# A change to a kernel

A Trainium2 kernel in Tile. Each change is traced through the code before it is run; then its result is given, and at the end why.

## The inputs

From the reference program:

~~~python
D_MODEL = 1024
BATCH = 1
SEQ = 256
DEPTH = 4
CTX_LEN = 256
GRID_W = 64
N_MIXERS = 3
WIDTH = D_MODEL
POOL_WINDOWS = (2, 4, 8, 16)
N_POOL_GROUPS = 4
POOL_GROUP = WIDTH // N_POOL_GROUPS
HEAD_DIM = 64
N_HEADS = WIDTH // HEAD_DIM
WIN_ROWS_MAX = 8
WIN_COLS = 16
CONV_WIDTH = 3
EPS = 1e-6
N_POOL_LAYERS = (DEPTH + 2) // 3
N_NA_LAYERS = (DEPTH + 1) // 3
N_CONV_LAYERS = DEPTH // 3
DEPTH_2 = 2
CHUNK = 64
D_HEAD = 64
QBLOCK = 128
ROPE_THETA = 10000.0
A_HEADS = 4
A_DV = 2 * D_HEAD
B_HEADS = 8
B_LOOKBACK = 8
B_BAND = (B_LOOKBACK + 1) * CHUNK
B_MAX_REL = 256
B_REL_SIZE = CHUNK + B_MAX_REL
C_HEADS = 4
C_DV = 2 * D_HEAD
N_BRANCH = 3
D_FF = 2816
A_QK = A_HEADS * 2 * D_HEAD
A_V = A_HEADS * A_DV
B_QKV = B_HEADS * D_HEAD
C_QK = C_HEADS * D_HEAD
C_V = C_HEADS * C_DV
SPLITS = (A_QK, A_QK, A_V, B_QKV, B_QKV, B_QKV, C_QK, C_QK, C_V, C_V, N_BRANCH * D_MODEL)
IN_COLS = sum(SPLITS)
_drawn_inputs = setup_inputs
def setup_inputs(seed=0):
    out = dict(first_inputs(seed))
    for name, value in second_inputs(seed + 1).items():
        if name != "x":
            out[name + "_2"] = value
    return out
def setup_inputs(seed=0):
    import zlib
    import numpy as np
    out = dict(_drawn_inputs(seed))
    spreads = {}
    factors = {'norm_g': 2.746,
     'na_rpb': 8.0,
     'conv_db': 8.0,
     'ffn1_norm_2': 3.905,
     'a_q_norm_2': 7.157,
     'a_k_norm_2': 6.998,
     'a_lambda_k1_2': 3.426,
     'a_subln_2': 13.165,
     'b_q_norm_2': 8.0,
     'b_k_norm_2': 8.0,
     'c_out_norm_2': 6.845,
     'ffn2_norm_2': 3.981,
     'b_rel_bias_2': 3.465}
    for name, (base, spread) in spreads.items():
        noise = np.random.default_rng([zlib.crc32(name.encode()), seed]).standard_normal(out[name].shape)
        drawn = base * np.exp(spread * noise) if base else spread * noise
        out[name] = __import__('jax').numpy.asarray(drawn.astype(out[name].dtype))
    for name, factor in factors.items():
        out[name] = (out[name] * factor).astype(out[name].dtype)
    return out
~~~

## The kernel

This version passes the check below. Parts that the changes do not touch are left out, as marked.

~~~python
import math
from contextlib import ExitStack
import numpy as np
import concourse.bass as bass
import concourse.tile as tile
from concourse import mybir
from concourse._compat import with_exitstack
F32 = mybir.dt.float32
F32R = mybir.dt.float32r
I32 = mybir.dt.int32
AF = mybir.ActivationFunctionType
ALU = mybir.AluOpType
AX = mybir.AxisListType
PSUM = bass.MemoryType.PSUM
P = 128
D = 1024
S = 256
KD = D // P
DEPTH = 4
DFF = 2816
KF = DFF // P
EPS = 1e-6
NEG = -1.0e30
HEAD = 64
CALL_LATE = 1
ADA_LATE = 7.0
LATE_A = 9.0
# ... lines 28 to 33 stand in the diff
MIX_A = 8.0
N_MM = 4
N_SC = 2
N_MS = 2
BK_N2 = 2
BK_N3 = 0
ST0 = 1
ST1 = 1
ST2 = 3
ST3 = 3
ST4 = 5
# ... lines 45 to 50 stand in the diff
H3 = 0.6
G1 = 3.0
G2 = 6.0
G3 = 0.4
BK_A2 = 0
BK_A3 = 2
# ... lines 57 to 74 left out
RAW_BUFS = 5
W_BUFS = 6
AHEAD = 5
def _consts():
# ... lines 79 to 92 left out
    for p in range(P):
        lo = min(max(63 - p % 64 - 8, 0), 48)
        nm[p, lo:lo + 16] = 0.0
# ... lines 96 to 113 left out
class _Unit:
    __slots__ = ("kind", "ap", "a", "b", "fn", "raw", "hi", "lo", "done")
    def __init__(self, kind, ap, a, b, fn=None):
        self.kind, self.ap, self.a, self.b, self.fn = kind, ap, a, b, fn
        self.raw = self.hi = self.lo = None
        self.done = False
@with_exitstack
def kernel_body(ctx: ExitStack, tc: tile.TileContext, I, csmall, cdec, out, stop=None):
    nc = tc.nc
    V, A, G, T = nc.vector, nc.scalar, nc.gpsimd, nc.tensor
    ctx.enter_context(tc.manual_schedule())
    per = ctx.enter_context(tc.tile_pool(name="per", bufs=1))
    wp = ctx.enter_context(tc.tile_pool(name="wp", bufs=1))
    sm = ctx.enter_context(tc.tile_pool(name="sm", bufs=2))
    psp = ctx.enter_context(tc.tile_pool(name="psp", bufs=1, space=PSUM))
    def mmb():
        return psp.tile([P, 512], F32, tag="mm", bufs=int(N_MM), name="mm")
# ... lines 131 to 136 left out
    units = []
    pos = {"emit": 0, "use": 0, "base": 0, "limit": None, "hold": None}
    def pump_dma():
        while pos["base"] < len(units) and units[pos["base"]].done:
            pos["base"] += 1
        n = 0
        i = pos["base"]
        while i < len(units) and n < RAW_BUFS:
            u = units[i]
            if u.kind != "call" and not u.done:
                n += 1
                if u.raw is None:
                    u.raw = wp.tile([P, u.a, u.b], F32, tag="raw", bufs=RAW_BUFS, name="raw")
                    nc.sync.dma_start(out=u.raw, in_=u.ap)
            i += 1
    def emit_next():
        u = units[pos["emit"]]
        pos["emit"] += 1
        if u.kind == "w":
            u.hi = wp.tile([P, u.a, u.b], F32R, tag="whi", bufs=W_BUFS, name="whi")
            u.lo = wp.tile([P, u.a, u.b], F32R, tag="wlo", bufs=W_BUFS, name="wlo")
# ... lines 158 to 165 left out
    def emit_to(i):
        while pos["emit"] < min(i, len(units)):
            emit_next()
# ... lines 169 to 180 left out
    def get():
        while units[pos["use"]].kind != "w":
            pos["use"] += 1
        fill()
        u = units[pos["use"]]
        pos["use"] += 1
        return u
# ... lines 188 to 216 left out
    def later(us, fn):
        clock["n"] += 1
        pend.append((clock["now"] + us, clock["n"], fn))
        pend.sort(key=lambda x: x[:2])
    def flush():
        while pend:
            pend.pop(0)[2]()
    def tick(us):
        clock["now"] += us
        while pend and pend[0][0] <= clock["now"]:
            pend.pop(0)[2]()
        for x in list(side):
            x.due += us * x.rate
            while x.due >= 1.0 and x.live:
                x.due -= 1.0
                x.step()
    def mm(o, lhsT, rhs, start, stop):
        T.matmul(o, lhsT=lhsT, rhs=rhs, start=start, stop=stop, skip_group_check=True)
    def mm3(o, lh, ll, rh, rl, start, stop):
        mm(o, lh, rh, start, False)
        mm(o, lh, rl, False, False)
        mm(o, ll, rh, False, stop)
    def halves(b):
        return [b[:, 0:256], b[:, 256:512]]
    def fm_unit(outs, u, kk, nk, rh, rl, n, fresh=None, k0=0):
        for m in range(2):
            c = slice(m * P, (m + 1) * P)
            for k in range(u.a):
                mm3(outs[m], u.hi[:, k, c], u.lo[:, k, c], rh(kk + k), rl(kk + k),
                    kk + k == k0 and (n != 256 or m == 0 if fresh is None else fresh), kk + k == (k0 - 1) % nk)
            tick(u.a * 0.327 * n / 256)
# ... lines 248 to 263 left out
        outs = two_outs(n)
# ... lines 265 to 270 left out
    def pair_units(W):
        us = w_cols(W, D, range(0, D, 256))
        return [us[4 * p + q] for p in range(2) for q in (0, 2, 1, 3)]
    def fm_pair(rh, rl):
        outs = [two_outs(256), two_outs(256)]
# ... lines 276 to 279 left out
    def tm_unit(banks, u, kk, xh, xl, tts):
        for tt in tts:
# ... lines 282 to 287 left out
            tick(u.a * 0.327)
    def tm_chunk(xh, xl, ntt):
        banks = [mmb() for _ in range(ntt // 2)]
        kk = 0
        while kk < KD:
            u = get()
# ... lines 294 to 296 left out
    def split(hi, lo, src):
        A.copy(hi, src)
        V.tensor_tensor(lo, src, hi.bitcast(F32), op=ALU.subtract)
# ... lines 300 to 309 left out
    HH = per.tile([P, KD, 516], F32R, name="HH")
    HL = per.tile([P, KD, 516], F32R, name="HL")
# ... lines 312 to 315 left out
    YH, YL = HH[:, :, 260:516], HL[:, :, 260:516]
    xr = xc[:, :, 0:256]
    PR = {}
    rows2 = []
    nrow2 = 0
    for nm, n in (("pool_scale", 16), ("conv_dw", 24), ("conv_db", 8), ("final_g", 8),
                  ("ffn1_norm_2", 16), ("mix_norm_2", 16), ("ffn2_norm_2", 16),
                  ("a_subln_2", 2), ("c_out_norm_2", 8)):
        rows2.append((nm, nrow2, n))
        PR[nm] = par2[:, nrow2:nrow2 + n]
        nrow2 += n
    for nm in ("b_q_norm_2", "b_k_norm_2"):
        PR[nm] = par2[:, nrow2:nrow2 + 2]
        nrow2 += 2
    PR["norm_g"] = par1[:, 0:32]
    adab = par1[:, 32:128].rearrange("p (l f) -> p l f", l=DEPTH)
# ... lines 332 to 337 left out
    def rsqrt(dst, src, mul, n):
        a = sm.tile([P, 32], F32, tag="rs_a", name="rs_a")[:, 0:n]
        t = sm.tile([P, 32], F32, tag="rs_t", name="rs_t")[:, 0:n]
        V.tensor_scalar(a, src, -mul / 4.5, -EPS / 4.5, op0=ALU.mult, op1=ALU.add)
# ... lines 342 to 349 left out
    def acc_sq(pool, tags, j, src, n, scale=None):
        if j == 0:
            sums[tags[0]] = pool.tile([P, 2, n], F32, tag=tags[0], name=tags[0])
            dst = sums[tags[0]]
        else:
            dst = pool.tile([P, 2, n], F32, tag=tags[1], name=tags[1])
        if scale is None:
            A.activation(dst, src, AF.Square)
        else:
            for m in range(2):
                A.activation(dst[:, m, :], src[:, m, :], AF.Square, scale=scale[:, m:m + 1])
        if j:
            V.tensor_tensor(sums[tags[0]], sums[tags[0]], dst, op=ALU.add)
    sums = {}
    def sum_cols(pool, tag, n):
        acc = sums.pop(tag)
        s1 = pool.tile([P, n], F32, tag="accs", name="accs")
        V.tensor_tensor(s1, acc[:, 0, :], acc[:, 1, :], op=ALU.add)
        b = msb()
        for tt in range(n // P):
            mm(b[:, tt:tt + 1], s1[:, tt * P:(tt + 1) * P], ones[:, 0:1], tt == 0, True)
# ... lines 371 to 376 left out
    def spread(n, dst, dg):
        b = msb()
        mm(b[:, 0:n], ones, dg.rearrange("p t q -> p (t q)"), True, True)
        A.copy(dst[:, 0:n], b[:, 0:n])
    def norm_cols(pool, n, tag="acc"):
        ss = sum_cols(pool, tag, n)
        rsqrt(rcol[:, 0:n // P], ss, 1.0 / D, n // P)
    def silu2(pool, dst, ps, n):
        th = pool.tile([P, n], F32, tag="th", bufs=2, name="th")
        A.activation(th, ps, AF.Tanh, scale=0.5)
        V.scalar_tensor_tensor(dst, th, 1.0, ps, op0=ALU.add, op1=ALU.mult)
    fb = ctx.enter_context(ExitStack())
    ap_ = fb.enter_context(tc.tile_pool(name="ada", bufs=1))
    cst_c = ap_.tile([P, KD, 32], F32, name="cst_c")
# ... lines 391 to 418 stand in the diff
            turn()
            cols()
        else:
            for us, fn in zip(when, (rows_, turn, cols)):
                later(us, fn)
    def ada_ap(i, k, blk):
# ... lines 425 to 444 stand in the diff
        for k in range(KD):
            def fn(raw, k=k):
                if k == 0:
                    hold["b"] = scb()
                for q in range(2):
                    j = 2 * (k % 2) + q
                    mm(hold["b"][32 * j:32 * j + 32, :], cst_c[:, k, :], raw[:, 0, q * 512:q * 512 + 512],
                       k < 2, k >= KD - 2)
            res.append(_Unit("fn", ada_ap(i, k, blk), 1, D, fn))
        res.append(_Unit("call", None, 0, 0, lambda: ada_cols(
            i, hold["b"], P, [(2, 8 * blk + 4 * j, (32 * j, 64 + 32 * j)) for j in range(2)])))
        return res
    open_ = []
    def ada_dve(i, blk):
        res, hold = [], {}
        for k in range(KD):
            def fn(raw, k=k):
                cc = csil[:, k:k + 1]
                if k == 0:
                    while len(open_) > 1:
                        open_[0]()
                    hold["a"] = ap_.tile([P, D], F32, tag="ada_acc", bufs=2, name="ada_acc")
                    V.tensor_scalar(hold["a"], raw[:, 0, :], cc, None, op0=ALU.mult)
                else:
                    V.scalar_tensor_tensor(hold["a"], raw[:, 0, :], cc, hold["a"], op0=ALU.mult, op1=ALU.add)
                if k == KD - 1:
                    open_.append(sums_)
            res.append(_Unit("fn", ada_ap(i, k, blk), 1, D, fn))
        def sums_():
# ... lines 474 to 477 left out
            for j in range(2):
                mm(b[32 * j:32 * j + 32, :], sel, hold["a"][:, 512 * j:512 * j + 512], True, True)
            ada_cols(i, b, 64, [(1, 8 * blk + 4 * j, (32 * j,)) for j in range(2)])
        res.append(_Unit("call", None, 0, 0, lambda: later(ADA_LATE, sums_)))
        return res
    def w_units(W, rows, c0, cb=256, kmax=4):
        res = []
        for k0 in range(0, rows // P, kmax):
            a = min(kmax, rows // P - k0)
            ap = W[k0 * P:(k0 + a) * P, c0:c0 + cb].rearrange("(k p) n -> p k n", p=P)
            res.append(_Unit("w", ap, a, cb))
        return res
    def w_cols(W, rows, cols):
        return [u for c in cols for u in w_units(W, rows, c)]
    def mixed(main, extra, weights=None):
        if weights is None:
            weights = [1] * len(main)
        res, e, late, t = [], 0, [], 0.0
        for q, u in enumerate(main):
            res.append(u)
            t += weights[q]
            late = [(n - 1, x) for n, x in late]
            while late and late[0][0] <= 0:
                res.append(late.pop(0)[1])
            while e < int(t / sum(weights) * len(extra) + 1e-6):
                if extra[e].kind == "call":
                    late.append((CALL_LATE, extra[e]))
                else:
                    res.append(extra[e])
                e += 1
        return res + [x for _, x in late]
    def pool_units(j, flat):
        cols = range(0, 2048, 256) if flat else [c + 256 * g for g in (3, 2, 1, 0) for c in (0, 1024)]
        grp = [_Unit("w", I["pool_w_grp"][j, 2 * g:2 * g + 2].rearrange("g (k p) n -> p (g k) n", p=P), 4, 256)
               for g in range(2)]
        wo = I["pool_w_out"][j]
# ... lines 514 to 526 stand in the diff
    na = [u for j in range(4) for c in (1024, 2048, 0) for u in w_units(nw, D, c + 256 * j)]
    na += w_cols(nw, D, range(3072, 4096, 256)) + pair_units(I["na_w_out"][0])
    weights = [2, 2, 2, 2, 1, 1] * 4 + [W_GATE] * 8 + [W_OUT] * 8
    units += na[:int(NA_PLAIN)] + mixed(na[int(NA_PLAIN):], ada_dve(1, 2) + [u for blk in range(3) for u in ada_dve(2, blk)]
                            + ada_dve(3, 0) + ada_dve(3, 1), weights[int(NA_PLAIN):])
    cw = I["conv_w_in"][0]
    cv = w_cols(cw, D, [c + 256 * j for j in range(4) for c in (1024, 2048, 3072, 0)])
    units += mixed(cv + pair_units(I["conv_w_out"][0]), [])
    pin, grp, pout = pool_units(1, False)
    units += pin[:10] + grp[1:] + pin[10:] + [pout[1], pout[3]] + grp[:1] + [pout[q] for q in (5, 7, 0, 2, 4, 6)]
    def ffn_units(nm, l):
        res = []
        for j in range(DFF // 256):
            res += w_units(I[nm + "_w_gate_2"][l], D, 256 * j) + w_units(I[nm + "_w_up_2"][l], D, 256 * j)
        return res + w_cols(I[nm + "_w_down_2"][l], DFF, range(0, D, 256))
    def mix_units(l):
        w = I["w_in_2"][l]
        res = w_cols(w, D, (0, 1024, 512, 1280, 256, 2560, 768, 2816, 1536, 2048, 1792, 2304, 4096, 4352,
                            3072, 3328, 3584, 3840))
        for i in range(3):
            wb = I["w_branch_" + "abc"[i] + "_2"][l]
            for j in range(4):
                res += w_units(w, D, 4608 + 1024 * i + 256 * j) + w_units(wb, 512, 256 * j)
        return res + w_cols(I["w_out_2"][l], D, range(0, D, 256))
    for l in range(2):
        units += ffn_units("ffn1", l) + mix_units(l) + ffn_units("ffn2", l)
# ... lines 553 to 567 left out
    with tc.tile_pool(name="start", bufs=1) as sp:
        G.memset(ones, 1.0)
        G.memset(cst_c, 0.0)
# ... lines 571 to 573 left out
        A.dma_start(out=crow[0:8, :], in_=I["c"].rearrange("a (k p) -> (a k) p", p=P))
        A.dma_start(out=crow[8:16, :], in_=I["c_ctx"].rearrange("(k p) -> k p", p=P))
        nc.sync.dma_start(out=cst, in_=csmall)
        xt = sp.tile([P, 4, D], F32, name="xt")
        nc.sync.dma_start(out=xt[:, 0:2, :], in_=I["x"][0].rearrange("(t p) f -> p t f", p=P))
        nc.sync.dma_start(out=xt[:, 2:4, :], in_=I["ctx"][0].rearrange("(t p) f -> p t f", p=P))
        r1 = sp.tile([P, P], F32, name="r1")
        r2 = ap_.tile([P, P], F32, name="r2")
        A.dma_start(out=r1[0:32, :], in_=flat_rows(I["norm_g"]))
        A.dma_start(out=r1[32:128, :], in_=flat_rows(I["ada_b"]))
        for nm, r0, n in rows2:
            G.dma_start(out=r2[r0:r0 + n, :], in_=flat_rows(I[nm]))
        r0 = rows2[-1][1] + rows2[-1][2]
        for nm in ("b_q_norm_2", "b_k_norm_2"):
            for hh in range(2):
                G.dma_start(out=r2[r0:r0 + 2, hh * 64:hh * 64 + 64], in_=I[nm])
# ... lines 590 to 596 left out
        A.activation(th, cr, AF.Tanh, scale=0.5)
        V.scalar_tensor_tensor(th, th, 1.0, cr, op0=ALU.add, op1=ALU.mult)
        V.tensor_scalar(csil, th, 0.5, None, op0=ALU.mult)
        V.tensor_copy(cst_c[:, :, 0], csil[:, 0:8])
        V.tensor_copy(cst_c[:, :, 1], csil[:, 8:16])
        ss = sp.tile([P, 4], F32, name="ss")
        junk = sp.tile([P, D], F32, name="junk")
        for tt in range(4):
            A.activation(junk, xt[:, tt, :], AF.Square, accum_out=ss[:, tt:tt + 1])
        for m in range(KD):
            b = mmb()
            for tt in range(4):
                T.transpose(b[:, tt * P:(tt + 1) * P], xt[:, tt, m * P:(m + 1) * P], ident)
# ... lines 610 to 624 stand in the diff
            if m < KD:
                V.tensor_tensor(xs[:, m, :], xs[:, m, :], rb[:, sl], op=ALU.mult)
                A.activation(HH[:, m, sl], xs[:, m, :], AF.Identity, bias=mods[i][:, s, m:m + 1])
            if m:
                q = m - 1
                V.scalar_tensor_tensor(HL[:, q, sl], xs[:, q, :], mods[i][:, s, q:q + 1],
                                       HH[:, q, sl].bitcast(F32), op0=ALU.add, op1=ALU.subtract)
        for m in range(KD + 1):
            later(us + gap * m, lambda m=m: step(m))
    def h_start(m, pool):
        u = pool.tile([P, 1024], F32, tag="y", bufs=2, name="y")
        for s in range(2):
            sl = slice(256 * s, 256 * s + 256)
            t = U[:, m, s, 8:264]
            g, sh = mods[0][:, s, 8 + m:9 + m], mods[0][:, s, m:m + 1]
            G.tensor_scalar(u[:, sl], t, g, sh, op0=ALU.mult, op1=ALU.add)
            A.activation(HH[:, m, sl], t, AF.Identity, scale=g, bias=sh)
        V.tensor_tensor(HL[:, m, 0:512], u[:, 0:512], HH[:, m, 0:512].bitcast(F32), op=ALU.subtract)
    def residual(i, j, outs, n, s0=0):
        m_ = mods[i]
        for m in range(2):
            ft = 2 * j + m
            for s in range(s0, s0 + n // 256):
                sl = slice(s * 256, s * 256 + 256)
                V.scalar_tensor_tensor(xc[:, ft, sl], outs[m][:, sl], m_[:, s, 16 + ft:17 + ft], xc[:, ft, sl],
                                       op0=ALU.mult, op1=ALU.add)
    def hx(n):
        return lambda k: HH[:, k, 0:n]
    def hl(n):
        return lambda k: HL[:, k, 0:n]
    def pool_scale05(pp, j):
        sc05 = pp.tile([P, KD], F32, name="sc05")
        V.tensor_scalar(sc05, PR["pool_scale"][:, 8 * j:8 * j + 8], 0.5, None, op0=ALU.mult)
# ... lines 658 to 661 left out
    def pool_means(pp, U, g, ns):
        up = U[:, 2 * g:2 * g + 2]
        E = V if ns == 2 else G
        cur = pp.tile([P, 2, ns, 272], F32, tag="sa", name="sa")
        E.tensor_tensor(cur[:, :, :, 1:272], up[:, :, :, 0:271], up[:, :, :, 1:272], op=ALU.add)
        lo_, hi_ = 1, 272
        for lev in range(g):
            d = 1 << lev
            tg = "sb" if lev % 2 == 0 else "sa"
            nxt = pp.tile([P, 2, ns, 272], F32, tag=tg, name=tg)
# ... lines 672 to 675 left out
        for m in range(2):
            for e0, c0 in ((0, 8), (8, 256)):
                E.tensor_tensor(cur[:, m, :, c0:c0 + 8], cur[:, m, :, c0:c0 + 8],
                                edge[:, g:g + 1, e0:e0 + 8].to_broadcast([P, ns, 8]), op=ALU.mult)
# ... lines 680 to 685 left out
    def pool_groups(pp, n, z, sc05, SG, OH, OL, order, bank=None):
        rest = None
        for at, g in enumerate(order):
            if at % 2 == 0:
                u = get()
            outs = two_outs(n) if bank is None else halves(bank())
            k0 = 2 * (g % 2)
            for m in range(2):
                c = slice(m * P, (m + 1) * P)
                for k in range(2):
                    zh, zl = z(2 * g + k)
                    mm3(outs[m], u.hi[:, k0 + k, c], u.lo[:, k0 + k, c], zh, zl, k == 0 and (n == 512 or m == 0), k == 1)
            y = pp.tile([P, 2, n], F32, tag="y", bufs=2, name="y")
            for m in range(2):
                ft = 2 * g + m
                V.scalar_tensor_tensor(y[:, m, :], outs[m], sc05[:, ft:ft + 1], SG[:, ft, :], op0=ALU.mult, op1=ALU.mult)
                A.copy(OH[:, ft, 0:n], y[:, m, :])
            if rest is not None:
                rest()
            def rest(g=g, y=y):
                o = slice(2 * g, 2 * g + 2)
                V.tensor_tensor(OL[:, o, 0:n], y, OH[:, o, 0:n].bitcast(F32), op=ALU.subtract)
        rest()
    def norm_half(s, pool):
        b = msb()
        for q in range(2):
            c0 = 256 * s + q * P
            mm(b[:, q:q + 1], rb[:, c0:c0 + P], ones[:, 0:1], q == 0, True)
        rsqrt(rcol[:, 2 * s:2 * s + 2], b[:, 0:2], 1.0 / D, 2)
# ... lines 715 to 719 left out
    def spread_half(s):
        b = msb()
        mm(b[:, 0:256], ones, halfdg[s], True, True)
        A.copy(rb[:, 256 * s:256 * s + 256], b[:, 0:256])
    halfdg = {}
    with tc.tile_pool(name="l0", bufs=1) as pp:
        SG = pp.tile([P, KD, 512], F32, name="SG")
        ZH = pp.tile([P, 4, 512], F32R, name="ZH")
        ZL = pp.tile([P, 4, 512], F32R, name="ZL")
        zs = {}
        pool_edges(U)
        def means(g, outs):
            for m in range(2):
                A.copy(U[:, 2 * g + m, :, 8:264], outs[m].rearrange("p (s t) -> p s t", s=2))
            pool_means(pp, U, g, 2)
            pool_less(U, g)
        def pooled(g):
            for m in range(2):
# ... lines 738 to 765 stand in the diff
            A.copy(par2[:, 0:nrow2], b[:, 0:nrow2])
# ... lines 767 to 778 stand in the diff
        for g in range(4):
            outs = fm_chunk(KD, hx(512), hl(512), 512)
            for m in range(2):
                silu2(pp, SG[:, 2 * g + m, :], outs[m], 512)
            if g < 2:
                pooled(g)
        pooled(2)
        pooled(3)
        pool_groups(pp, 512, lambda ft: zs[ft], sc05_[0], SG, HH, HL, (0, 1, 2, 3))
        sums_ = None
        for jj in range(2):
            outs = fm_chunk(KD, hx(512), hl(512), 512)
            residual(0, jj, outs, 512)
            acc_sq(pp, ("sa", "sb"), jj, xc[:, 2 * jj:2 * jj + 2, :], 512)
        acc = sums.pop("sa")
        us = get_held(4)
        both = [two_outs(512), two_outs(512)]
        for s in (1, 0):
            sl = slice(256 * s, 256 * s + 256)
            for jj in range(2, 4):
                outs = both[jj - 2]
                for q in range(2):
                    fm_unit([o[:, sl] for o in outs], us[2 * jj - 4 + q], 4 * q, KD, lambda k: HH[:, k, sl],
                            lambda k: HL[:, k, sl], 256, s == 1)
                    if s == 0:
                        let_go()
                def update(s=s, jj=jj, outs=outs, sl=sl):
                    residual(0, jj, outs, 256, s)
                    sq = pp.tile([P, 2, 256], F32, tag="sb", name="sb")
                    A.activation(sq, xc[:, 2 * jj:2 * jj + 2, sl], AF.Square)
                    V.tensor_tensor(acc[:, :, sl], acc[:, :, sl], sq, op=ALU.add)
                if s == 0 and jj == 2:
                    later(UPD_LATE, update)
                else:
                    update()
            V.tensor_tensor(rb[:, sl], acc[:, 0, sl], acc[:, 1, sl], op=ALU.add)
            if s == 1:
                flush()
                for m in range(KD):
                    G.tensor_scalar(xc[:, m, sl], xc[:, m, sl], mods[1][:, 1, 8 + m:9 + m], None, op0=ALU.mult)
                later(H1, lambda: norm_half(1, pp))
                later(H2, lambda: spread_half(1))
                make_h(1, 1, xc[:, :, sl], H2 + .3, H3)
        flush()
    l0x.close()
    if stop == 0:
        with tc.tile_pool(name="dbg", bufs=1) as dbg:
# ... lines 826 to 828 left out
    with tc.tile_pool(name="l1", bufs=1) as np_:
        kT = np_.tile([P, KD, 512], F32, name="kT")
        qT = np_.tile([P, KD, 256], F32, name="qT")
        vv = np_.tile([P, 4, D], F32, name="vv")
        oT = xc[:, :, 256:512]
        rpb = I["na_rpb"]
        ready, done = [0], [0]
        def na_bias(h):
            t = np_.tile([P, 640], F32, tag="nb", bufs=2, name="nb")
            tv = t[:, 0:384].rearrange("p (i c) -> p i c", c=64)
            for half in range(2):
                off = rpb.offset + (h * 15 + 5 - half) * 31 + 15 - 63
                src = bass.AP(rpb.tensor, off, [[1, 64], [31, 6], [1, 64]])
                G.dma_start(out=tv[64 * half:64 * half + 64], in_=src)
            G.memset(t[:, 384:640], 0.0)
            G.tensor_tensor(tv, tv, namask.unsqueeze(1).to_broadcast([P, 6, 64]), op=ALU.add)
            return t
        def na_gen():
# ... lines 847 to 849 left out
            def s1(n):
# ... lines 851 to 853 left out
                mm(sc, qT[pb:pb + 64, ft, t * P:(t + 1) * P], kT[pb:pb + 64, ft, :], True, True)
# ... lines 855 to 860 left out
                V.tensor_tensor_reduce(out=L.rearrange(two, a=2), in0=sc.rearrange(two, a=2), in1=bz,
                                       scale=-1.0, scalar=3.0e38, op0=ALU.add, op1=ALU.min, accum_out=mx[:, 0:1])
                A.activation(L, L, AF.Exp, scale=-1.0, bias=mx[:, 0:1], accum_out=mx[:, 1:2])
# ... lines 864 to 872 left out
            def s2(n):
# ... lines 874 to 880 left out
                A.copy(wt[h][:, :, t * P:(t + 1) * P], b.rearrange("p (k q) -> p k q", k=4))
# ... lines 882 to 905 left out
        for j in range(4):
            xh, xl = lambda k, tt: HH[:, k, tt * P:(tt + 1) * P], lambda k, tt: HL[:, k, tt * P:(tt + 1) * P]
            if j == 0:
# ... lines 909 to 911 left out
                us = get_held(4)
# ... lines 913 to 963 left out
    nrm = ctx.enter_context(tc.tile_pool(name="nrm", bufs=1, side="right"))
    dgs = {}
    def norm_a():
        norm_cols(nrm, 256)
        dgs["t"] = diag(nrm, 256, rcol)
    def norm_b():
# ... lines 970 to 984 left out
    def to_next(i):
        def tail(jj):
            operand(jj, mods[i][:, 0, 8:16])
            acc_sq(nrm, ("acc", "sq"), jj, xr[:, 2 * jj:2 * jj + 2, :], 256)
        return tail
    def in_chunks(n, step, between=None):
        later(IN_A, norm_a)
        later(IN_B, norm_b)
        first = None
        for q in range(n):
            outs = fm_chunk(KD, hx(258), hl(258), 258)
# ... lines 996 to 998 left out
            if q == 1:
                flush()
                step(0, first)
            step(q, outs)
            if between is not None and q in between:
                between[q]()
    def normed(pool, outs):
        t = pool.tile([P, 2, 256], F32, tag="nt", bufs=3, name="nt")
        col = sm.tile([P, 2], F32, tag="ncol", bufs=4, name="ncol")
        for m in range(2):
            A.copy(col[:, m:m + 1], outs[m][:, 256:257])
# ... lines 1010 to 1013 left out
    if stop == 1:
        with tc.tile_pool(name="dbg", bufs=1) as dbg:
# ... lines 1016 to 1018 left out
    with tc.tile_pool(name="l2", bufs=1) as cp:
        dw = PR["conv_dw"].rearrange("p (w f) -> p w f", w=3)
        kept = {}
        def conv_step(n, outs):
# ... lines 1023 to 1028 left out
            elif q == 1:
# ... lines 1030 to 1033 left out
                for m in range(2):
# ... lines 1035 to 1037 left out
                    A.activation(cv[:, m, :], zp[:, m, 1:257], AF.Identity, scale=dw[:, 1, ft:ft + 1],
                                 bias=PR["conv_db"][:, ft:ft + 1])
# ... lines 1040 to 1043 left out
            elif q == 2:
# ... lines 1045 to 1048 left out
                A.activation(sg, t, AF.Tanh, scale=0.5)
# ... lines 1050 to 1058 left out
        flush()
        shift_cols(3)
        layer_out(2, to_next(3))
    if stop == 2:
        with tc.tile_pool(name="dbg", bufs=1) as dbg:
# ... lines 1064 to 1068 left out
    fnp = fnx.enter_context(tc.tile_pool(name="fnp", bufs=1, side="right"))
    fg = PR["final_g"]
    gmul = nrm.tile([P, KD], F32, tag="gmul", name="gmul")
    V.tensor_tensor(gmul, fg, PR["ffn1_norm_2"][:, 0:8], op=ALU.mult)
    with tc.tile_pool(name="l3", bufs=1) as pp:
        sc05 = pool_scale05(pp, 1)
        U = pp.tile([P, KD, 1, 272], F32, name="U")
        SG = pp.tile([P, KD, 256], F32, name="SG")
        OH, OL = pp.tile([P, KD, 256], F32R, name="OH"), pp.tile([P, KD, 256], F32R, name="OL")
        pool_edges(U)
        def pool_step(q, outs):
            g = 3 - q // 2
            t, col = normed(pp, outs)
            if q % 2 == 0:
                for m in range(2):
                    A.activation(U[:, 2 * g + m, 0, 8:264], t[:, m, :], AF.Identity, bias=col[m])
                pool_means(pp, U, g, 1)
                def rest():
                    if rests.pop(g, None):
# ... lines 1088 to 1094 stand in the diff
                sg = SG[:, 2 * g:2 * g + 2, :]
                A.activation(sg, t, AF.Tanh, scale=0.5)
                V.scalar_tensor_tensor(sg, sg, 1.0, t, op0=ALU.add, op1=ALU.mult)
        rests = {}
        def groups(order, bank):
            for g in order:
                rests.get(g, int)()
            pool_groups(pp, 256, lambda ft: (YH[:, ft, :], YL[:, ft, :]), sc05, SG, OH, OL, order, bank)
        def out_half(c, k0):
            fm_unit(outs[c], get(), k0, KD, lambda k: OH[:, k, :], lambda k: OL[:, k, :], 256, None, 4)
        in_chunks(8, pool_step, {4: lambda: groups((3, 2), msb)})
        outs = [two_outs(256) for _ in range(4)]
        out_half(0, 4)
        out_half(1, 4)
        groups((1, 0), msb)
        out_half(2, 4)
        out_half(3, 4)
        for jj in range(4):
            out_half(jj, 0)
# ... lines 1114 to 1121 stand in the diff
        rsqrt(rcol[:, 0:2], ss, 1.0 / D, 2)
        a = fnp.tile([P, 2], F32, tag="fn_a", name="fn_a")
        r1c = rcol[:, 0:2]
        V.tensor_tensor(a, ss2, r1c, op=ALU.mult)
        V.tensor_tensor(a, a, r1c, op=ALU.mult)
        r2c = fnp.tile([P, 2], F32, tag="r2c", name="r2c")
        rsqrt(r2c, a, 1.0 / D, 2)
        V.tensor_tensor(r2c, r2c, r1c, op=ALU.mult)
        dgs["t"] = diag(nrm, 256, r2c)
        dgs["f"] = diag(fnp, 256, rcol)
    def final_norm_b():
        spread(256, rb, dgs["t"])
        rb1 = fnp.tile([P, 256], F32, tag="rb1", name="rb1")
        spread(256, rb1, dgs["f"])
        def rest():
            for m in range(KD):
# ... lines 1138 to 1144 stand in the diff
            for j in range(4):
                out_tile(j, dbg)
        return
    rbb = rb[:, 0:256].unsqueeze(1).to_broadcast([P, 2, 256])
    def residual2(j, gnext, pool):
        if gnext is None:
            later(OUT_LATE, lambda: out_tile(j, pool))
# ... lines 1152 to 1158 stand in the diff
            def up(j, gb, ub):
                t1 = fp.tile([P, 2, 256], F32, tag="t1", bufs=2, name="t1")
                V.tensor_tensor(t1, gb, rbb, op=ALU.mult)
                th = fp.tile([P, 2, 256], F32, tag="th", bufs=2, name="th")
                A.activation(th, t1, AF.Tanh, scale=0.5)
                V.scalar_tensor_tensor(t1, th, 1.0, t1, op0=ALU.add, op1=ALU.mult)
                V.tensor_tensor(t1, ub, t1, op=ALU.mult)
                split(UH[:, 2 * j:2 * j + 2, :], UL[:, 2 * j:2 * j + 2, :], t1)
            first = []
# ... lines 1168 to 1173 stand in the diff
                    up(*first)
                ub = fm_bank(KD, hx(256), hl(256))
                if j:
                    up(j, gb, ub)
                else:
                    first = (j, gb, ub)
            for j in range(4):
                b = fm_bank(KF, lambda k: UH[:, k, :], lambda k: UL[:, k, :])
                y = fp.tile([P, 2, 256], F32, tag="t1", bufs=2, name="t1")
                V.scalar_tensor_tensor(y, b, 0.25, rbb, op0=ALU.mult, op1=ALU.mult)
                xj = xr[:, 2 * j:2 * j + 2, :]
                V.tensor_tensor(xj, xj, y, op=ALU.add)
                residual2(j, gnext, fp)
            flush()
    def tables(l):
        def tabt(tag, shape):
            return tabp.tile(shape, F32, tag=tag, name=tag)
        gn = tabt("gn", [P, 2, HEAD])
        tabs = tabt("tabs", [P, 2, 2, 2, HEAD])
        for q, nm in enumerate(("a_q_norm_2", "a_k_norm_2")):
            G.dma_start(out=gn[:, q, :], in_=I[nm][l:l + 1, :].to_broadcast([P, HEAD]))
            g1 = gn[:, q:q + 1, :].to_broadcast([P, 2, HEAD])
            V.tensor_tensor(tabs[:, q, 0], c2, g1, op=ALU.mult)
            V.tensor_tensor(tabs[:, q, 1, :, 0:32], s2[:, :, 0:32], g1[:, :, 32:64], op=ALU.mult)
            V.tensor_tensor(tabs[:, q, 1, :, 32:64], s2[:, :, 32:64], g1[:, :, 0:32], op=ALU.mult)
        lam_init = 0.8 - 0.6 * math.exp(-0.3 * l)
        lv = tabt("lv", [P, 4, HEAD])
        for q, nm in enumerate(("a_lambda_q1_2", "a_lambda_k1_2", "a_lambda_q2_2", "a_lambda_k2_2")):
            G.dma_start(out=lv[:, q, :], in_=I[nm][l:l + 1, :].to_broadcast([P, HEAD]))
        le = tabt("le", [P, 2])
        nlam = tabt("nlam", [P, 1])
        lj = tabt("lj", [P, HEAD])
        for q in range(2):
            V.tensor_tensor_reduce(out=lj, in0=lv[:, 2 * q, :], in1=lv[:, 2 * q + 1, :], scale=1.0, scalar=0.0,
                                   op0=ALU.mult, op1=ALU.add, accum_out=le[:, q:q + 1])
        A.activation(le, le, AF.Exp)
        V.tensor_tensor(nlam, le[:, 1:2], le[:, 0:1], op=ALU.subtract)
        V.tensor_scalar(nlam, nlam, -lam_init, None, op0=ALU.add)
        gcol = tabt("gcol", [P, 8])
        V.tensor_scalar(gcol[:, 0:1], PR["a_subln_2"][:, l:l + 1], 1.0 - lam_init, None, op0=ALU.mult)
        V.scalar_tensor_tensor(gcol[:, 1:2], PR["b_q_norm_2"][:, l:l + 1], 0.125, PR["b_k_norm_2"][:, l:l + 1],
                               op0=ALU.mult, op1=ALU.mult)
        V.tensor_scalar(gcol[:, 4:8], PR["c_out_norm_2"][:, 4 * l:4 * l + 4], 0.5, None, op0=ALU.mult)
        return tabs, nlam, gcol
    def mix(l, tabs, nlam, gcol, gnext):
        with tc.tile_pool(name="mix", bufs=1) as xp:
# ... lines 1220 to 1224 left out
            rel = I["b_rel_bias_2"]
# ... lines 1226 to 1233 left out
            def project():
                banks = tm_chunk(lambda k, tt: HH[:, k, tt * P:(tt + 1) * P],
                                 lambda k, tt: HL[:, k, tt * P:(tt + 1) * P], 2)
                return banks[0].rearrange("p (t f) -> p t f", t=2)
            def scaled(dst, ps, col):
                for tt in range(2):
                    A.activation(dst[:, tt, :], ps[:, tt, :], AF.Copy, scale=col[:, tt:tt + 1])
            def head_norm(zs, muls):
                ss = scratch("h_ss", [P, 2, 8], 2)
                r = scratch("h_r", [P, 2, 8], 2)
                for q, z in enumerate(zs):
                    sq = scratch("ra", [P, 2, 256], 2)
                    A.activation(sq, z, AF.Square)
                    V.tensor_reduce(out=ss[:, q, :], in_=sq.rearrange("p t (h d) -> p (t h) d", d=HEAD), axis=AX.X,
                                    op=ALU.add)
                rsqrt(r.rearrange("p q h -> p (q h)"), ss.rearrange("p q h -> p (q h)"), 1.0 / HEAD, 16)
                for q, z in enumerate(zs):
                    zv = z.rearrange("p t (h d) -> p (t h) d", d=HEAD)
                    rq = r[:, q, :].unsqueeze(2).to_broadcast([P, 8, HEAD])
# ... lines 1253 to 1255 left out
            def rotate(z, C, Sn):
# ... lines 1257 to 1264 left out
                V.tensor_tensor(zv, zv, C.unsqueeze(2).to_broadcast([P, 2, 4, HEAD]), op=ALU.mult)
                V.tensor_tensor(z, z, ra, op=ALU.add)
            turned = [0]
            def to_features(z, dst, scale=None, late=LATE_C):
                def go():
# ... lines 1270 to 1274 left out
                    if scale is None:
# ... lines 1276 to 1452 left out
            def c_gen(qk, v, scg):
# ... lines 1454 to 1466 left out
                def s3(h):
                    L = L_.pop(h)
                    b = (msb, scb, mmb)[int(BK_C3)]()
                    d = slice(h * P, (h + 1) * P)
                    mm(b[:, 0:P], L[:, 0:P], v[:, 0, d], True, True)
                    mm(b[:, P:2 * P], L[:, P:2 * P], v[:, 0, d], True, False)
                    mm(b[:, P:2 * P], L[:, 2 * P:3 * P], v[:, 1, d], False, True)
# ... lines 1474 to 1501 left out
            later(MIX_A, norm_a)
            def first_v():
                ps = project()
                flush()
# ... lines 1506 to 1517 left out
            for j in range(2):
                b = fm_bank(KD, hx(256), hl(256))
# ... lines 1520 to 1522 left out
                A.activation(th, t1, AF.Tanh, scale=0.5)
# ... lines 1524 to 1538 left out
            for i in range(3):
# ... lines 1540 to 1545 left out
                for j in range(4):
                    b = fm_bank(KD, hx(256), hl(256))
                    tg = scratch("z", [P, 2, 256], 4)
                    V.tensor_tensor(tg, b, rbb, op=ALU.mult)
                    A.activation(tg, tg, AF.Tanh, scale=0.5)
# ... lines 1551 to 1560 left out
                            split(YH[:, o:o + 2, :], YL[:, o:o + 2, :], mg[:, 2 * q:2 * q + 2, :])
            for j in range(4):
                b = fm_bank(KD, lambda k: YH[:, (k + 4) % 8, :], lambda k: YL[:, (k + 4) % 8, :])
                xj = xr[:, 2 * j:2 * j + 2, :]
                V.scalar_tensor_tensor(xj, b, 0.5, xj, op0=ALU.mult, op1=ALU.add)
                residual2(j, gnext, xp)
# ... lines 1567 to 1574 stand in the diff
                    out_tile(j, dbg)
            return
        mix(l, *tb, gain("ffn2_norm_2", l))
        if stop == 5 + 3 * l:
            with tc.tile_pool(name="dbg", bufs=1) as dbg:
                for j in range(4):
                    out_tile(j, dbg)
            return
        ffn(norm_a, norm_b, gain("ffn1_norm_2", 1) if l == 0 else None)
        if stop == 6 + 3 * l and l == 0:
            with tc.tile_pool(name="dbg", bufs=1) as dbg:
# ... lines 1586 to 1588 left out
_INS = [
    "x", "c", "ctx", "c_ctx", "norm_g", "ada_w", "ada_b", "pool_w_in", "pool_w_grp", "pool_scale",
    "pool_w_out", "na_w_in", "na_rpb", "na_w_out", "conv_w_in", "conv_dw", "conv_db", "conv_w_out",
    "final_g", "ffn1_norm_2", "ffn1_w_gate_2", "ffn1_w_up_2", "ffn1_w_down_2", "mix_norm_2", "w_in_2",
# ... lines 1593 to 1597 left out
def kernel(**inputs):
# ... lines 1599 to 1601 left out
    arrays, I = {}, {}
    consts = _consts()
    for name, a in [(n, inputs[n]) for n in _INS] + list(consts.items()):
# ... lines 1605 to 1607 left out
        I[name] = ap
    out = nc.dram_tensor("out_0_dram", (1, S, D), F32, kind="ExternalOutput").ap()
    with tile.TileContext(nc) as tc:
        kernel_body(tc, I, I["small"], I["dec"], out)
    r = _run(nc, [arrays], core_ids=[0])
    return r.results[0]["out_0_dram"]
~~~

## The check

Each version is built for the chip and then run in the instruction-level simulator with its race detector on. The run must end, and the outputs must be finite and agree with the reference within bounds. A version can fail by a data race, a semaphore race, a deadlock, NaN or inf, wrong values, a read of memory that it has not written, or a refusal by the build. The simulator fills memory that was never written with NaN and refuses most reads of bytes that still belong to an earlier tile. Tile gives a tile its slot at its first write; tiles of one tag take their slots in the order in which the code first writes them, while other ready work may be reordered; a deadlock over slots is found when the kernel is built.

## Change 1, to the kernel above

~~~diff
--- before.py
+++ after.py
@@ -28,6 +28,9 @@
 LATE_B = 9.0
 LATE_C = 9.0
 LATE_K = 2.0
+QT1 = 0.6
+QT2 = 0.7
+ACC_LATE = 6.0
 WAIT_B = 1
 IN_A = 7.0
 IN_B = 9.5
@@ -45,6 +48,7 @@
 ST5 = 5
 ST6 = 11
 REST = 3.0
+REST_K = 1.6
 NA_PLAIN = 7
 H1 = 2.5
 H2 = 5.5
@@ -391,28 +395,28 @@
     sel = ap_.tile([P, 32], F32, name="sel")
     csil = ap_.tile([P, 16], F32, name="csil")
     mods = {}
-    def ada_cols(i, b, n, items, when=(0.5, 4.5, 5.5)):
+    def ada_cols(i, b, n, items, when=(0.5, 4.5, 5.5), nt=4):
         if i not in mods:
             mods[i] = ap_.tile([P, 2, 24], F32, tag="mods", bufs=4, name="mods")
         m = mods[i]
         row = ap_.tile([P, 512], F32, tag="adarow", name="adarow")
         hold = {}
         def rows_():
-            A.copy(row[0:n, :], b[0:n, :])
+            A.copy(row[0:n, 0:nt * P], b[0:n, 0:nt * P])
         def turn():
             hold["t"] = msb().rearrange("p (s q) -> p s q", q=P)
-            for s in range(4):
+            for s in range(nt):
                 T.transpose(hold["t"][:, s, 0:n], row[0:n, s * P:(s + 1) * P], ident[0:n, 0:n])
         def cols():
             tv = hold["t"]
             for nr, f, rows in items:
-                mv = m[:, 0:nr, f:f + 4]
-                add = adab[:, i, f:f + 4].unsqueeze(1).to_broadcast([P, nr, 4])
+                mv = m[:, 0:nr, f:f + nt]
+                add = adab[:, i, f:f + nt].unsqueeze(1).to_broadcast([P, nr, nt])
                 for q in rows:
-                    V.tensor_tensor(mv, tv[:, :, q:q + nr].rearrange("p s r -> p r s"), add, op=ALU.add)
+                    V.tensor_tensor(mv, tv[:, 0:nt, q:q + nr].rearrange("p s r -> p r s"), add, op=ALU.add)
                     add = mv
                 if 8 <= f < 16:
-                    g = PR["norm_g"][:, 8 * i + f - 8:8 * i + f - 4].unsqueeze(1).to_broadcast([P, nr, 4])
+                    g = PR["norm_g"][:, 8 * i + f - 8:8 * i + f - 8 + nt].unsqueeze(1).to_broadcast([P, nr, nt])
                     V.scalar_tensor_tensor(mv, mv, 1.0, g, op0=ALU.add, op1=ALU.mult)
         if when is None:
             rows_()
@@ -425,20 +429,20 @@
         return I["ada_w"][i][k * P:(k + 1) * P, blk * D:(blk + 1) * D].rearrange("(a p) n -> p a n", a=1)
     def ada_start(h):
         res, hold = [], {}
-        for k in range(0, KD, 2):
+        for k in range(0, KD, 4):
             for blk in range(2):
                 def fn(raw, k=k, blk=blk):
                     if k == 0 and blk == 0:
                         hold["b"] = scb()
-                    for q in range(2):
-                        mm(hold["b"][32 * blk:32 * blk + 32, :], cst_c[:, k + q, :], raw[:, q, :],
+                    for q in range(4):
+                        mm(hold["b"][32 * blk:32 * blk + 32, 0:256], cst_c[:, k + q, :], raw[:, q, :],
                            k + q == 0, k + q == KD - 1)
-                c0 = blk * D + 512 * h
-                res.append(_Unit("fn", I["ada_w"][0][k * P:(k + 2) * P, c0:c0 + 512].rearrange("(a p) n -> p a n", p=P),
-                                 2, 512, fn))
+                c0 = blk * D + 256 * h
+                res.append(_Unit("fn", I["ada_w"][0][k * P:(k + 4) * P, c0:c0 + 256].rearrange("(a p) n -> p a n", p=P),
+                                 4, 256, fn))
         res.append(_Unit("call", None, 0, 0, lambda: ada_cols(
-            0, hold["b"], 64, [(2, 8 * blk + 4 * h, (32 * blk,)) for blk in range(2)],
-            (0.0, 1.2, 2.0) if h else None)))
+            0, hold["b"], 64, [(2, 8 * blk + 2 * h, (32 * blk,)) for blk in range(2)],
+            (0.0, QT1, QT2) if h else None, 2)))
         return res
     def ada_pe(i, blk):
         res, hold = [], {}
@@ -514,13 +518,14 @@
         return w_cols(I["pool_w_in"][j], D, cols), grp, w_cols(wo, D, range(0, D, 256))
     pin, grp, pout = pool_units(0, True)
     pout = grp + pout
-    a0 = ada_start(0)
-    n_half = len(a0)
-    units += a0 + [pin[0], pin[2]]
-    n_main = len(units)
-    a1 = ada_start(1)
-    units += a1[:6] + [pin[1], pin[3]] + a1[6:]
-    n_start = len(units)
+    units += ada_start(0)
+    n_first = len(units)
+    units += [pin[0], pin[2]]
+    n_quarter = []
+    for h in range(1, 4):
+        units += ada_start(h)
+        n_quarter.append(len(units))
+        units += [pin[1], pin[3]] if h == 2 else []
     units += pin[4:10] + mixed(pin[10:], ada_pe(0, 2) + ada_pe(1, 0) + ada_dve(3, 2))
     units += mixed(pout, ada_pe(1, 1))
     nw = I["na_w_in"][0]
@@ -610,15 +615,15 @@
             V.tensor_copy(xc[:, m, :], b)
         rsqrt(rcol, ss, 1.0 / D, 4)
         dg = diag(sp, 512, rcol)
-        emit_to(3)
+        emit_to(2)
         spread(512, rb, dg)
-        emit_to(6)
+        emit_to(4)
         b = msb()
         T.transpose(b[:, 0:128], r1, ident)
         A.copy(par1, b[:, 0:128])
-        for m in range(4):
+        for m in range(2):
             normed_start(m)
-        emit_to(n_half)
+        emit_to(n_first)
     def make_h(i, s, xs, us, gap=0.75):
         sl = slice(256 * s, 256 * s + 256)
         def step(m):
@@ -738,28 +743,33 @@
                 ft = 2 * g + m
                 zs[ft] = (ZH[:, ft, :], ZL[:, ft, :]) if g < 2 else (HH[:, ft, 0:512], HL[:, ft, 0:512])
                 split(*(z.rearrange("p (s t) -> p s t", s=2) for z in zs[ft]), U[:, ft, :, 8:264])
-        for m in range(4):
+        for m in range(2):
             h_start(m, pp)
-            emit_to(min(n_half + m + 1, n_main))
-        for m in range(4, KD):
+            emit_to(n_first + m + 1)
+        for m in range(2, KD):
             normed_start(m)
-        pos["limit"] = n_main
         both = [two_outs(512), two_outs(512)]
-        firsts = []
-        for q in range(2):
-            firsts.append(get())
-        emit_to(n_main + int(ST0))
-        steps = iter([int(x) for x in (ST1, ST2, ST3, ST4, ST5, ST6)])
-        for k in range(4):
+        def start_unit(q, k):
+            u = us[2 * (k // 4) + q]
+            for m in range(2):
+                c = slice(m * P, (m + 1) * P)
+                mm3(both[q][m], u.hi[:, k % 4, c], u.lo[:, k % 4, c], HH[:, k, 0:512], HL[:, k, 0:512], k == 0, k == KD - 1)
+                tick(0.654)
+        pos["limit"] = n_first + 2
+        us = [get(), get()]
+        for h in range(3):
             for q in range(2):
-                u = firsts[q]
-                for m in range(2):
-                    c = slice(m * P, (m + 1) * P)
-                    mm3(both[q][m], u.hi[:, k, c], u.lo[:, k, c], HH[:, k, 0:512], HL[:, k, 0:512], k == 0, False)
-                tick(2 * 0.654)
-                emit_to(n_main + next(steps, 11))
+                start_unit(q, 2 * h)
+            emit_to(n_quarter[h])
+            for q in range(2):
+                start_unit(q, 2 * h + 1)
+            flush()
+            if h == 1:
+                pos["limit"] = n_quarter[1] + 2
+                us += [get(), get()]
+            for m in range(2):
+                h_start(2 * h + 2 + m, pp)
         pos["limit"] = None
-        flush()
         def params():
             b = msb()
             T.transpose(b[:, 0:nrow2], r2[0:nrow2, :], ident[0:nrow2, 0:nrow2])
@@ -767,12 +777,11 @@
             sc05_.append(pool_scale05(pp, 0))
         sc05_ = []
         later(15.0, params)
-        for m in range(4, KD):
-            h_start(m, pp)
         for g in range(4):
             if g < 2:
                 outs = both[g]
-                fm_unit(outs, get(), 4, KD, hx(512), hl(512), 512)
+                for k in range(KD - 2, KD):
+                    start_unit(g, k)
             else:
                 outs = fm_chunk(KD, hx(512), hl(512), 512)
             means(g, outs)
@@ -1088,7 +1097,7 @@
                         pool_less(U, g)
                         split(YH[:, 2 * g:2 * g + 2, :], YL[:, 2 * g:2 * g + 2, :], U[:, 2 * g:2 * g + 2, 0, 8:264])
                 rests[g] = rest
-                later(REST + 1.6 * g, rest)
+                later(REST + REST_K * g, rest)
             else:
                 for m in range(2):
                     A.activation(t[:, m, :], t[:, m, :], AF.Identity, bias=col[m])
@@ -1114,8 +1123,10 @@
             residual(3, jj, outs[jj], 256)
             src = xr[:, 2 * jj:2 * jj + 2, :]
             operand(jj, gmul)
-            acc_sq(nrm, ("acc", "sq"), jj, src, 256)
-            acc_sq(fnp, ("acc2", "sq"), jj, src, 256, scale=fg[:, 2 * jj:2 * jj + 2])
+            def squares(jj=jj, src=src):
+                acc_sq(nrm, ("acc", "sq"), jj, src, 256)
+                acc_sq(fnp, ("acc2", "sq"), jj, src, 256, scale=fg[:, 2 * jj:2 * jj + 2])
+            later(ACC_LATE, squares)
     def final_norm_a():
         ss = sum_cols(nrm, "acc", 256)
         ss2 = sum_cols(fnp, "acc2", 256)
@@ -1138,7 +1149,6 @@
                 V.scalar_tensor_tensor(xr[:, m, :], xr[:, m, :], fg[:, m:m + 1], rb1, op0=ALU.mult, op1=ALU.mult)
             fnx.close()
         later(10.0, rest)
-    flush()
     fb.close()
     if stop == 3:
         with tc.tile_pool(name="dbg", bufs=1) as dbg:
@@ -1152,7 +1162,7 @@
         else:
             operand(j, gnext)
             acc_sq(nrm, ("acc", "sq"), j, xr[:, 2 * j:2 * j + 2, :], 256)
-    def ffn(na_, nb_, gnext):
+    def ffn(na_, nb_, gnext, beside_=None):
         with tc.tile_pool(name="ffn", bufs=1) as fp:
             UH = fp.tile([P, KF, 256], F32R, name="UH")
             UL = fp.tile([P, KF, 256], F32R, name="UL")
@@ -1168,6 +1178,8 @@
             later(FF_LATE, na_)
             for j in range(KF // 2):
                 gb = fm_bank(KD, hx(256), hl(256))
+                if j == 4 and beside_ is not None:
+                    beside_()
                 if j == 1:
                     flush()
                     nb_()
@@ -1567,8 +1579,9 @@
     def gain(nm, l):
         return PR[nm][:, 8 * l:8 * l + 8]
     for l in range(2):
-        tb = tables(l)
-        ffn(*((final_norm_a, final_norm_b) if l == 0 else (norm_a, norm_b)), gain("mix_norm_2", l))
+        tb = []
+        ffn(*((final_norm_a, final_norm_b) if l == 0 else (norm_a, norm_b)), gain("mix_norm_2", l),
+            lambda: tb.extend(tables(l)))
         if stop == 4 + 3 * l:
             with tc.tile_pool(name="dbg", bufs=1) as dbg:
                 for j in range(4):
~~~

### Trace

1. Hunks in diff order.
   - Constants: adds `QT1=0.6`, `QT2=0.7`, `ACC_LATE=6.0`, `REST_K=1.6`.
   - `ada_cols`: gains `nt`; touches `row`, `mods`, the transpose bank and slices of `adab` and `norm_g`.
   - `ada_start`: quarters (256 columns, 4 k-tiles per unit) replace halves; touches the `scb` bank and `raw`.
   - Unit list: new order, with `n_first` and `n_quarter`.
   - Start block: `emit_to(2)`, `emit_to(4)`, two `normed_start` calls, `emit_to(n_first)`.
   - Layer 0: `start_unit`, a three-trip loop, `us`, limits, interleaved `h_start`, shorter g = 0, 1.
   - `later(REST + REST_K * g, rest)`: the same number.
   - Layer 3 tail: `squares` is deferred by 6.0 and the `flush()` before `fb.close()` goes.
   - `ffn`: `beside_` runs at j == 4 and calls `tables(l)`; `tb` becomes a list.

2. Quarter units. For h = 1, k runs 0, 4 and blk 0, 1, giving four "fn" units plus one call. Each AP is rows `k*P:(k+4)*P` by 256 columns, so the tile is [128,4,256], or 4096 B per partition, the same bytes as the former [128,2,512]. Columns start at `blk*1024 + 256*h`; the last trip, h = 3 and blk = 1, covers 1792..2047. The four quarters tile 0..2047 exactly.

3. Do the two accumulation groups in one bank clear each other? blk 0 writes partitions 0..31 and blk 1 writes 32..63, interleaved, each with start at `k + q == 0`. The Trainium skill's PSUM page limits the clearing to the bank and the 32-partition quadrants written, so groups in different quadrants are independent. `k + q` reaches 7 at k = 4, q = 3. Closed.

4. `ada_cols` with nt = 2. `A.copy(row[0:64, 0:256], b[0:64, 0:256])` reads only written elements. `turn` fills s = 0, 1 and columns 0..63; `cols` reads `tv[:, 0:2, q:q + 2]` with q = 0 or 32, all written. `mv`, the rearranged `tv` and `add` are all [P,2,2]. For blk = 1, h = 3, f = 14, gain columns are 6..7 and scale columns 14..15. With nt = 4 the old slices return: `8i+f-8+4` equals `8i+f-4`. Only one tensor input is in PSUM. Closed.

5. Indices. ada0 is 0..4 and `n_first` = 5. pin[0], pin[2] are 5, 6. ada1 is 7..11, so `n_quarter[0]` = 12. ada2 is 12..16, so `n_quarter[1]` = 17. pin[1], pin[3] are 17, 18. ada3 is 19..23, so `n_quarter[2]` = 24. Each column group has two units, so pin[0]/pin[1] are the k halves of columns 0..255 and pin[2]/pin[3] of 256..511. The rest continues at pin[4].

6. Does the immediate call of ada0 read `par1` before its write? `emit_to(4)` emits indices 0..3 only. `A.copy(par1, b[:, 0:128])` follows, and index 4 is emitted by `emit_to(n_first)`. The order is right, and `mods[0]` columns 0, 1, 8, 9 then exist for `h_start(0)` and `h_start(1)`. Their inputs come from `normed_start(0)` and `(1)`; 2..7 follow before any later `h_start`.

7. The loop by hand.
   - First: `limit` = 7 and the two gets return indices 5, 6, already emitted by `emit_to(6)` and `emit_to(7)`.
   - h = 0: k = 0 for both q; `emit_to(12)`; k = 1; `flush()`; `h_start(2)`, `h_start(3)`. These read mods columns 2, 3, 10, 11, written by ada1.
   - h = 1: k = 2; `emit_to(17)`; k = 3; `flush()`; `limit` = 19; the gets skip non-"w" entries to 17 and 18; `h_start(4)`, `(5)` use ada2.
   - h = 2: k = 4 takes `us[2]`, `us[3]`, with HH[:, 4] written. `emit_to(24)`; k = 5; `flush()`; `h_start(6)`, `(7)` use ada3.
   - g = 0, 1: k = 6, 7. Each bank gets k = 0..7 once, starting at 0 and stopping at 7.
   The body of `fill` is left out, so its exact reach is not visible; it must supply the unit `get` returns.

8. Can `turn` run before `rows_`, or `adarow` be overwritten? Due times are 0.0, 0.6, 0.7. The first tick of 0.654 runs `rows_`, then `turn`; the second runs `cols`. `flush()` ends each trip before the next `ada_cols`, so the single `adarow` slot is free of pending closures.

9. Slots. `both` takes four `mm` banks, equal to `N_MM` = 4; quarters use `scb` and `msb` only, so no fifth `mm` is asked for before `means(0, ...)` reads. For `whi`, w-units 0..3 are the four pins. The next w-unit is asked for at g = 2, after all reads of those four, so w-unit 6 on reuses finished slots. No slot waits on a read written later.

10. Is `us` rebound while `start_unit` needs it? `us = get_held(4)` comes after the g loop; the `us` in `ada_cols`, `later` and `make_h` are local. Is `params` late? It is due 15.0 after the loop. Ticks are 2.6 + 2.6 for g = 0, 1 and about 10.5 each for g = 2, 3, so it runs in g = 2, before `sc05_[0]` is read.

11. Deferred squares. `jj` and `src` are default arguments, so the closures do not share the last value. Equal delays keep jj order, so jj = 0 creates `sums["acc"]` and `sums["acc2"]`. They allocate from `nrm` and `fnp`, neither closed by `fb.close()` or the end of "l3". Do leftover pool closures touch closed memory? By the time `groups` uses them each `rest` has run, and `if rests.pop(g, None)` would make a second call empty. Older ada closures had run at the latest by the flush at q == 1 of `in_chunks`.

12. Is `final_norm_a` able to run before squares(3)? squares(3) is due at T + 6.0, and `later(FF_LATE, na_)` is registered at the same T, as no `tick` stands between. `pend` is sorted by time, then number. The order holds if `FF_LATE` is at least 6.0; otherwise `sums.pop` comes early and squares(3) meets a missing key. The value of `FF_LATE` is left out, so this stays open. The visible siblings are `IN_A` = 7.0 and `MIX_A` = 8.0. `xr` is not rescaled early: `rest` is registered by `nb_` after the flush at j == 1, 10.0 later. Whether `operand` defers anything is also left out; `residual2` calls it without an immediate flush.

13. Tables. KF // 2 = 11, so j == 4 is reached once. `tb.extend(tables(l))` gives three items for `mix(l, *tb, ...)`, after `ffn` returns. For l = 1 the single-buffer tags are rewritten after mix(0) has been written in full. DMA into `gn` and `lv` precedes their V reads under the same tile names. The opening of `tabp` is left out; its tags and sizes are unchanged.

14. Weighing. No certain fault appears. The riskiest new access is `sums["acc"]` in deferred squares(3) against `sum_cols` in `final_norm_a`; it is closed by the `pend` sort only with `FF_LATE` at least 6.0. The riskiest read in the start, `h_start(2h+2+m)` on `mods[0]`, is closed by the `flush()` just before it. The forecast is a pass.

Verdict before the run: it passes the check (chance of passing: 81 in 100).

### Result

The version passed the check.

## Why change 1 passed

A near version read memory that it had not written, or went out of bounds:

~~~text
RuntimeError: Attempt to read data for sbuf tensor par1_74 (id: 11) accessed memory that's uninitialized
~~~

From that version to this one:

~~~diff
--- before.py
+++ after.py
@@ -616,7 +616,7 @@
         rsqrt(rcol, ss, 1.0 / D, 4)
         dg = diag(sp, 512, rcol)
-        emit_to(3)
+        emit_to(2)
         spread(512, rb, dg)
-        emit_to(6)
+        emit_to(4)
         b = msb()
         T.transpose(b[:, 0:128], r1, ident)
~~~

The call unit of the first quarter runs its closures at once, because `(0.0, QT1, QT2) if h else None` gives None for h = 0. `ada_cols` then calls `cols`, which reads `adab`, a slice of `par1`, and `PR["norm_g"]`, also `par1`. Only `A.copy(par1, b[:, 0:128])` writes those bytes.

The new `ada_start(0)` has four "fn" units and one call, so the call is index 4 and `n_first` is 5. `emit_to(4)` emits indices 0 to 3. The copy is traced next, and `emit_to(n_first)` emits index 4 after it.

The near version kept `emit_to(3)` and `emit_to(6)`. `emit_to(6)` also emits indices 4 and 5, so the call reads `par1` before its copy. Its message names `par1_74` as uninitialized, which fits.

In the kernel before the change, `ada_start(0)` had eight "fn" units and the call was index 8, so `emit_to(6)` stopped short of it.

The deciding rule is the checker's, given in the message: bytes that a VectorE instruction such as those in `cols` reads must have been written. Tile cannot supply a write that the code traces only later.

On a chip. No chip run of this version is shown, and a pass in the simulator leaves that open.

The trace in hindsight. The forecast was right. Step 6 decided it: it asks whether the immediate call reads `par1` too early and closes it with index 4 against `emit_to(4)`. Step 14 names the flushed `h_start` reads as the start's riskiest, but the near run broke at step 6's place.

The recounts hold: 5, 12, 17 and 24 for the marks, 4096 bytes per unit, 11 trips in `ffn`.

Step 12 was left open on the unprinted `FF_LATE` and `operand`; the pass settles that squares(3) comes before `final_norm_a` for the values used. Step 7 rested on the unseen body of `fill`, step 9 on `two_outs`, and step 13 on the unseen `tabp`; the pass supports all three in the simulator.

To carry over. When a change regroups a list of deferred units, recount the index of every immediate call against each literal `emit_to(n)`, and check that whatever the call reads is written before that point.
